# A change to a kernel

A Trainium2 kernel in Tile. Each change is traced through the code before it is run; then its result is given, and at the end why.

## The inputs

From the reference program:

~~~python
D_MODEL = 2048
BATCH = 1
SEQ = 1024
DEPTH = 1
PLE_DIM = 256
D_MIX = D_MODEL
D_GLA = D_MIX // 2
D_SB = D_MIX - D_GLA
GLA_HEADS = 4
GLA_DK = (D_GLA // 2) // GLA_HEADS
GLA_DV = D_GLA // GLA_HEADS
GLA_GATE_RANK = 16
GLA_TAU = 16.0
GLA_CHUNK = 64
SB_HEADS = 8
SB_DH = D_SB // SB_HEADS
SB_BLOCK = 128
EPS = 1e-6
GLA_QK = GLA_HEADS * GLA_DK
SPLITS = [GLA_QK, GLA_QK, D_GLA, D_GLA, GLA_GATE_RANK, D_SB, D_SB, D_SB, D_SB]
D_IN = sum(SPLITS)
kernel_name = "hybrid_gla_stickbreaking_parallel_heads"
_drawn_inputs = setup_inputs
def setup_inputs(seed: int = 0) -> dict:
    key = jax.random.key(seed)
    ks = jax.random.split(key, 12)
    f32 = jnp.float32
    x = jax.random.normal(ks[0], (BATCH, SEQ, D_MODEL), f32)
    p = jax.random.normal(ks[1], (DEPTH, BATCH, SEQ, PLE_DIM), f32)
    g_pre = 1.0 + 0.02 * jax.random.normal(ks[2], (DEPTH, D_MODEL), f32)
    w_in = jax.random.normal(ks[3], (DEPTH, D_MODEL, D_IN), f32) * D_MODEL ** -0.5
    w_a2 = jax.random.normal(ks[4], (DEPTH, GLA_GATE_RANK, GLA_QK), f32) * GLA_GATE_RANK ** -0.5
    b_a = 0.1 * jax.random.normal(ks[5], (DEPTH, GLA_QK), f32)
    g_gla_head = 1.0 + 0.02 * jax.random.normal(ks[6], (DEPTH, GLA_DV), f32)
    w_out = jax.random.normal(ks[7], (DEPTH, D_MIX, D_MODEL), f32) * D_MIX ** -0.5
    g_post = 1.0 + 0.02 * jax.random.normal(ks[8], (DEPTH, D_MODEL), f32)
    w_ple_gate = jax.random.normal(ks[9], (DEPTH, D_MODEL, D_MODEL), f32) * D_MODEL ** -0.5
    b_ple_gate = 0.02 * jax.random.normal(ks[10], (DEPTH, D_MODEL), f32)
    w_ple_proj = jax.random.normal(ks[11], (DEPTH, PLE_DIM, D_MODEL), f32) * PLE_DIM ** -0.5
    return {"x": x, "p": p, "g_pre": g_pre, "w_in": w_in, "w_a2": w_a2, "b_a": b_a,
            "g_gla_head": g_gla_head, "w_out": w_out, "g_post": g_post,
            "w_ple_gate": w_ple_gate, "b_ple_gate": b_ple_gate, "w_ple_proj": w_ple_proj}
def setup_inputs(seed=0):
    import zlib
    import numpy as np
    out = dict(_drawn_inputs(seed))
    spreads = {}
    factors = {}
    for name, (base, spread) in spreads.items():
        noise = np.random.default_rng([zlib.crc32(name.encode()), seed]).standard_normal(out[name].shape)
        drawn = base * np.exp(spread * noise) if base else spread * noise
        out[name] = __import__('jax').numpy.asarray(drawn.astype(out[name].dtype))
    for name, factor in factors.items():
        out[name] = (out[name] * factor).astype(out[name].dtype)
    return out
~~~

## The kernel

This version passes the check below. Parts that the changes do not touch are left out, as marked.

~~~python
from collections import deque
import functools
import heapq
import itertools
import numpy as np
import concourse.bass as bass
from concourse import mybir
from concourse._compat import with_exitstack
F32 = mybir.dt.float32
F32R = mybir.dt.float32r
U8 = mybir.dt.uint8
U16 = mybir.dt.uint16
QT = 256
AF = mybir.ActivationFunctionType
ALU = mybir.AluOpType
P = 128
D = 2048
T = 1024
HT = 512
KT = D // P
HALVES = (0, 1)
GLA_HEADS = 4
SB_HEADS = 8
DK = 128
TAU = 16.0
EPS = 1e-6
PLE = 256
LEVELS = (64, 32, 16, 8, 4, 2, 1)
OFF_GQ, OFF_GK, OFF_GV, OFF_GG, OFF_LR = 0, 512, 1024, 2048, 3072
OFF_SQ, OFF_SK, OFF_SV, OFF_SG = 3088, 4112, 5136, 6160
def unit_offsets():
    offs = []
    for h in range(GLA_HEADS):
        offs += [OFF_GK + P * h, OFF_GQ + P * h, OFF_GV + 2 * P * h, OFF_GV + 2 * P * h + P]
    for h in range(SB_HEADS):
        offs += [OFF_SK + P * h, OFF_SQ + P * h, OFF_SV + P * h]
    return offs
RATE_GLA = 1.0
W0, W1, WT = 3, 7, (1, 3, 2, 2, 2, 2, 3, 0)
RATE_SB = 0.9
W3 = 4
V_MID, V_END, VW = ("X", "X"), ("E", "E"), 3
L1, L2, PERIOD = 8, 8, 5
W = 2 * HT
KP = KT // 2
LAG = 10
RATE_BG = 0.5
RATE_TAIL = 1.1
LAST_11 = 4
PACE_QKV, PACE_TAIL = 15, 4
@with_exitstack
def layer(ctx, tc, xT, w_in, w_gate, w_lr, w_a2, b_a, g_pre, g_head, w_out, g_post,
          w_g, b_g, w_p, pT, ident, masks, sel_in, out):
    nc = tc.nc
    V, A, G, PE = nc.vector, nc.scalar, nc.gpsimd, nc.tensor
    dma = nc.sync.dma_start
    dma2 = nc.sync.dma_start
    const = ctx.enter_context(tc.tile_pool(name="const", bufs=1))
    def gap(pool, n):
        pool.tile([P, n // 4], F32, name=f"gap{len(gaps)}")
        gaps.append(n)
    gaps = []
    gap(const, 128)
    act = ctx.enter_context(tc.tile_pool(name="act", bufs=1))
    top = ctx.enter_context(tc.tile_pool(name="top", bufs=1, side="right"))
    gap(top, 224)
    w_open = tc.tile_pool(name="w", bufs=4, side="right")
    wpool = w_open.__enter__()
    dram = ctx.enter_context(tc.tile_pool(name="dram", bufs=1, space=bass.MemoryType.DRAM))
    psum = ctx.enter_context(tc.tile_pool(name="psum", bufs=1, space=bass.MemoryType.PSUM))
    serial = [0]
    def nm(base):
        serial[0] += 1
        return f"{base}_{serial[0]}"
    def ps(tag):
        bufs = {"dn": 4, "z": 2, "t": 1, "o": 1}[tag]
        return psum.tile([P, HT], F32, tag=tag, name=nm(tag), bufs=bufs)
    def load_const(ap, dt=F32):
        t = const.tile(list(ap.shape), dt, name=nm("c"))
        dma(t, ap)
        return t
    def mm(o, lhsT, rhs, start, stop):
        PE.matmul(o, lhsT, rhs, start=start, stop=stop)
    def f(t):
        return t.bitcast(F32)
    A.preload_act_table_set("natural_log_exp_and_others")
    gpre_s = const.tile(list(g_pre.shape), F32, name=nm("c"))
    G.dma_start(gpre_s, g_pre)
    gap(const, 192)
    ones_r = const.tile([P, P], F32R, name="ones_r")
    def split(hi, lo, src, eng=None):
        A.activation(hi, src, AF.Copy)
        (eng or V).tensor_tensor(lo, src, f(hi), op=ALU.subtract)
    def raw_tile():
        return wpool.tile([P, HT], F32, tag="raw", name=nm("raw"), bufs=2)
# ... lines 96 to 98 left out
    def wload(src):
        n = src.shape[-1]
        with tc.high_priority(offset=700):
            raw = new_raw[turn_raw[0] % len(new_raw)]()
            turn_raw[0] += 1
            hi = wpool.tile([P, HT], F32R, tag="hi", name=nm("hi"))
            lo = wpool.tile([P, HT], F32R, tag="lo", name=nm("lo"))
            dma(raw[:, :n], src)
            split(hi[:, :n], lo[:, :n], raw[:, :n], lo_eng[turn_raw[0] % len(lo_eng)])
        return hi, lo
    def act_wide(hf, kp):
        return (act.tile([P, W], F32R, tag=f"h{hf}_{kp}", name=nm("ah")),
                act.tile([P, W], F32R, tag=f"l{hf}_{kp}", name=nm("al")))
    def part(t, k):
        return t[:, (k % 2) * HT:(k % 2 + 1) * HT]
    def front(t):
        return t[:, :QT]
    def back(t):
        return t[:, QT:][:, ::-1]
    def mixed(out, a, b, fn):
        fn(out[:, :QT], front(a), front(b))
        fn(out[:, QT:], back(a), back(b))
    def times(out, a, b):
        V.tensor_tensor(out, a, b, op=ALU.mult)
    def parts(pairs):
        return [tuple(part(t, i) for t in pair) for pair in pairs for i in range(2)]
    def dense(wsrc, acts, halves, evac):
# ... lines 126 to 138 left out
        for hf in halves:
# ... lines 140 to 142 left out
    urgent, jobs, beside = deque(), deque(), deque()
    rate = [0.0, 0.0]
    pace = [0, PACE_QKV]
    def advance(queue):
        while queue:
            if next(queue[0], None) is not None:
                return True
            queue.popleft()
        return False
    def step():
        advance(urgent)
        pace[0] += 1
        if pace[0] % pace[1] == 0:
            advance(beside)
        rate[0] += rate[1]
        while rate[0] >= 1.0:
            rate[0] -= 1.0
            advance(jobs)
    def column_sums(z, src, hi, lo):
        split(hi, lo, src)
        mm(z, ones_r, hi, True, False)
        mm(z, ones_r, lo, False, True)
    def rsqrt_mean(acc, n, dst, new):
        z = ps("z")
        column_sums(z, acc, new(F32R), new(F32R))
        a, y, t = new(), new(), new()
        V.tensor_scalar(a, z, 1.0 / n, EPS, op0=ALU.mult, op1=ALU.add)
        A.activation(y, a, AF.Ln)
        A.activation(y, y, AF.Exp, scale=-0.5)
        V.tensor_tensor(t, y, y, op=ALU.mult)
        V.tensor_tensor(t, t, a, op=ALU.mult)
        V.tensor_scalar(t, t, -0.5, 1.5, op0=ALU.mult, op1=ALU.add)
        V.tensor_tensor(dst, y, t, op=ALU.mult)
    def new_rstd(hf):
        return const.tile([P, HT], F32, tag=f"rstd{hf}", name=nm("rstd"))
    rstd = {}
    def U(n):
        return [w_in[n, q] for q in range(4)]
# ... lines 181 to 185 left out
    with tc.tile_pool(name="start", bufs=1) as sp:
        ones = sp.tile([P, P], F32, name="ones")
# ... lines 188 to 190 left out
        for _ in range(14):
            mm(warm[:, :P], ones, ones, True, True)
        lr_raw = sp.tile([P, KT, 16], F32, name="lr_raw")
        lr_w = sp.tile([P, KT, 32], F32, name="lr_w")
# ... lines 195 to 197 left out
        def square(hf, k, raw):
            if k == 0:
                acc[hf] = new_rstd(hf)
                A.activation(acc[hf], raw, AF.Square)
                return
            sq = sp.tile([P, HT], F32, tag=f"sq{hf}", name=nm("sq"), bufs=2)
            A.activation(sq, raw, AF.Square)
            V.tensor_tensor(acc[hf], sq, acc[hf], op=ALU.add)
        def three(n, hf, k, w):
            ah, al = x_act[hf][k]
            (hi, lo), sl = w[n], slice(k % 4 * P, (k % 4 + 1) * P)
            mm(first[n][hf], hi[:, sl], ah, k == 0, False)
            mm(first[n][hf], lo[:, sl], ah, False, False)
            mm(first[n][hf], hi[:, sl], al, False, k == KT - 1)
        for q in range(4):
            w = [wload(w_in[n, q]) for n in range(2)]
            for kk in range(4):
                k = 4 * q + kk
                for hf in HALVES:
                    raw = sp.tile([P, HT], F32, tag="xraw", name=nm("xraw"), bufs=20)
# ... lines 218 to 242 left out
        for hf in HALVES:
            for k in range(KT - 4, KT):
                three(1, hf, k, w)
        idn, gpost_s, bg_s, ba_s, ghead_s = (load_const(a) for a in (ident, g_post, b_g, b_a, g_head))
# ... lines 247 to 249 left out
    o_d = [[dram.tile([P, W], F32, name=f"o_d{kp}_{hf}") for kp in range(KP)] for hf in HALVES]
    og_d = [[dram.tile([P, W], F32, name=f"og_d{n}_{hf}") for n in range(KP)] for hf in HALVES]
    keep = ctx.enter_context(tc.tile_pool(name="keep", bufs=1, reuse_waits="tile"))
    with tc.tile_pool(name="att", bufs=1, reuse_waits="tile") as ap:
        BUFS = {"u": 12, "E": 2, "X": 2, "s": 2, "q": 1, "v": 1, "b": 1, "st": 2, "o": 1, "eb": 4}
        GLA_BUFS = {"a2": 1, "a2c": 2, "sg": 1, "lr": 1, "kt": 1, "o2": 1, "mask": 1}
        SB_BUFS = {"E2": 2, "s2": 2, "X2": 1}
        own = [tc.tile_pool(name="gla", bufs=1, reuse_waits="tile")]
        own.append(own[0].__enter__())
        def to_sb():
            own[0].__exit__(None, None, None)
            own[0] = tc.tile_pool(name="sb", bufs=1, reuse_waits="tile")
            own[1] = own[0].__enter__()
        def at(tag, shape=(P, HT), dt=F32):
            pool, bufs = (ap, BUFS[tag]) if tag in BUFS else (own[1], {**GLA_BUFS, **SB_BUFS}[tag])
            return pool.tile(list(shape), dt, tag=tag, name=nm(tag), bufs=bufs)
# ... lines 266 to 268 left out
        mask_s = at("mask", (P, 8 * QT), U8)
# ... lines 270 to 274 left out
        pick = const.tile([P, 4], F32, name="pick")
        gap(const, 224)
        V.tensor_copy(pick, sel[:, P:P + 4])
        def evac_plain(dst, scale=None, paired=True):
            def scaled(out, a, b):
                V.scalar_tensor_tensor(out, a, scale, b, op0=ALU.mult, op1=ALU.mult)
            def go(hf, p):
                dst[hf] = at("u")
                fn = times if scale is None else scaled
                if paired:
                    mixed(dst[hf], p, rstd[hf], fn)
                else:
                    fn(dst[hf], p, rstd[hf])
            return go
        def evac_turned(dst, parts):
            def go(hf, p):
                vt = at("v")
                if parts == 1:
                    mixed(vt, p, rstd[hf], times)
                    dst[hf] = at("u")
                else:
                    times(vt, p, rstd[hf])
                    dst[hf] = (at("u", dt=F32R), at("u", dt=F32R))
                urgent.append(turn(vt, dst[hf], parts))
            return go
        def turn_by_dma(src, n, mid, tag):
            pl = at(mid, (P, 2 * n), U16)
            A.activation(pl.rearrange("p (two n) -> p two n", two=2),
                         src.bitcast(U16)[:, :2 * n].rearrange("p (n two) -> p two n", two=2), AF.Copy)
            tt = at(tag, (P, 2 * n), U16)
            nc.sync.dma_start(tt.rearrange("p (c t) -> p c t", t=P), pl, transpose=True)
            return tt.rearrange("p (two c t) -> p two c t", two=2, t=P)
        def turn(vt, dst, parts):
            w = turn_by_dma(vt, HT, V_MID[parts - 1], V_END[parts - 1])
            for _ in range(VW):
                yield 1
            full = dst if parts == 1 else at("o")
            V.tensor_copy(full.bitcast(U16).rearrange("p (c t two) -> p two c t", c=4, two=2), w)
            if parts == 2:
                split(*dst, full)
            yield 1
        def view(t, start, *dims):
            return bass.AP(t.tensor, t.offset + start, [t.ap[0]] + [list(d) for d in dims])
        def keys(t, hl):
            return view(t, 0, (QT + hl, 2), (2 * hl, P // hl), (1, hl))
        def queries(t, hl):
            return view(t, hl, (QT - hl, 2), (2 * hl, P // hl), (1, hl))
        def four(t):
            return t.rearrange("p (s c t) -> p s c t", s=2, t=P)
        def ch(t, c):
            return t[:, c * P:(c + 1) * P]
        gate_w = {}
        def gates(h):
            if h == GLA_HEADS:
                return
            a2, a2h = at("a2", (P, P)), at("X", (P, P), F32R)
            dma2(a2, w_a2[:, h * P:(h + 1) * P])
            split(a2h, a2, a2)
            V.tensor_scalar(a2, a2, pick[:, 1:2], None, op0=ALU.mult)
            V.scalar_tensor_tensor(a2, f(a2h), pick[:, 0:1], a2, op0=ALU.mult, op1=ALU.add)
            a2c = [at("a2c", (P, P), F32R) for _ in HALVES]
            for hf in HALVES:
                V.tensor_scalar(a2c[hf], a2, pick[:, 2 + hf:3 + hf], None, op0=ALU.mult)
            gate_w[h] = a2c
        def gla(h, kp, qp, vp):
# ... lines 340 to 345 left out
            for hf in HALVES:
# ... lines 347 to 373 left out
                for _ in range(W0):
                    yield 1
                def factors(hl):
                    ref = view(b, hl - 1, (QT + 1, 2), (2 * hl, P // hl), (0, hl))
                    e = at("E")
                    V.tensor_tensor(keys(e, hl), ref, keys(b, hl), op=ALU.subtract)
                    V.tensor_tensor(queries(e, hl), queries(b, hl), ref, op=ALU.subtract)
                    A.activation(e, e, AF.Exp, scale=1.0 / TAU)
                    x = at("X")
                    times(view(x, 0, (hl, 2), (2 * hl, P // hl), (1, hl)), keys(e, hl), keys(k, hl))
                    times(x[:, QT:].rearrange("p (s n h) -> p s n h", s=2, h=hl), queries(e, hl), queries(q, hl))
                    return x
                def put(li, z):
                    hl = LEVELS[li]
                    m = mask_s[:, QT * li:QT * (li + 1)]
                    V.copy_predicated(queries(sc, hl), *(t.rearrange("p (s n h) -> p s n h", s=2, h=hl)
                                                         for t in (m, z[:, :QT])))
                def level(li, x):
                    z = ps("z")
                    to, moving = (t.rearrange("p (s j m) -> p s j m", s=2, j=2) for t in (z[:, :QT], x[:, QT:]))
                    for j in range(2):
                        mm(to[:, :, j], ch(x, j), moving[:, :, j], True, True)
                    put(li, z)
                def sums(src):
                    n = src.shape[-1]
                    hi, lo = at("X", dt=F32R), at("E", dt=F32R)
                    split(hi[:, :n], lo[:, :n], src)
                    return hi[:, :n], lo[:, :n]
                def add_up(hi, lo):
                    n = hi.shape[-1]
                    z = ps("z")
                    mm(z[:, :n], ones_r, hi, True, False)
                    mm(z[:, :n], ones_r, lo, False, True)
                    return z
                def prep_diag():
                    e = at("E")
                    V.tensor_tensor(e, k, q, op=ALU.mult)
                    return sums(e)
                def put_diag(x):
                    c4 = "p (c t) -> p c t"
                    V.copy_predicated(sc.rearrange(c4, c=4),
                                      mask_s[:, 7 * QT:7 * QT + P].rearrange(c4, c=1).to_broadcast([P, 4, P]),
                                      add_up(*x).rearrange(c4, c=4))
                def prep_one():
                    e = at("E", (P, QT))
                    e4 = e.rearrange("p (s n h) -> p s n h", s=2, h=1)
                    V.tensor_tensor(e4, queries(b, 1), keys(b, 1), op=ALU.subtract)
                    A.activation(e, e, AF.Exp, scale=1.0 / TAU)
                    times(e4, e4, keys(k, 1))
                    times(e4, e4, queries(q, 1))
                    return sums(e)
                terms = [(prep_diag, put_diag)]
                for li in range(6):
                    terms.append((functools.partial(factors, LEVELS[li]), functools.partial(level, li)))
                terms.append((prep_one, lambda x: put(6, add_up(*x))))
                def turn_keys():
                    tp = ps("t")
                    for c in range(4):
                        PE.transpose(ch(tp, c), ch(ke, c), idn)
                    ket = at("kt")
                    A.activation(ket, tp, AF.Copy)
                    return ket
                def states(chunks):
                    ds = ps("t")
                    todo = [c for c in chunks if (hf, c) != (1, 2)]
                    for i, c in enumerate(todo):
                        for dv in range(2):
                            mm(ch(ds, 2 * i + dv), ch(ket, c), ch(vp[dv][hf], c), True, True)
                    for i, c in enumerate(todo):
                        S, d = at(next(state_tags), (P, 256)), ds[:, 256 * i:256 * i + 256]
                        if Ss[-1] is None:
                            A.activation(S, d, AF.Copy)
                        else:
                            V.scalar_tensor_tensor(S, Ss[-1], eb[:, c:c + 1], d, op0=ALU.mult, op1=ALU.add)
                        Ss.append(S)
                xs = [terms[0][0]()]
                for _ in range(W1):
                    yield 1
                for i in range(len(terms)):
                    if i + 1 < len(terms):
                        xs.append(terms[i + 1][0]())
                    for _ in range(WT[i]):
                        yield 1
                    if i == 0:
                        ket = turn_keys()
                    terms[i][1](xs[i])
                    if i == 4:
                        states((0, 1))
                yield 1
                ot = (at("o"), at("o2"))
                for pr in range(2):
                    op = ps("o").rearrange("p (v t) -> p v t", v=2)
                    for c in ((0, 1), (3, 2))[pr]:
                        S = Ss.pop(0)
                        for dv in range(2):
                            reg = ch(op[:, dv], c % 2)
                            mm(reg, ch(vp[dv][hf], c), ch(sc, c), True, S is None)
                            if S is not None:
                                mm(reg, ch(S, dv), ch(qe, c), False, True)
                    if pr == 0:
                        states((3, 2))
# ... lines 475 to 494 left out
        def sb():
# ... lines 496 to 498 left out
            def pause(n):
                for _ in range(n):
                    tick[0] += 1
                    while later and later[0][0] <= tick[0]:
                        heapq.heappop(later)[2]()
                    yield 1
            def at_tick(t, fn):
                heapq.heappush(later, (tick[0] + t, len(order), fn))
                order.append(0)
# ... lines 508 to 510 left out
            for h in range(SB_HEADS):
# ... lines 512 to 522 left out
                def query(hf, qi):
                    if (hf, qi) not in qs and qi < 4:
                        t = at("st", (P, 256), F32R)
                        split(t[:, :P], t[:, P:], ch(qp[hf], qi))
                        qs[hf, qi] = t
                    return qs.get((hf, qi))
                def scores(hf, qi, c0):
                    S = (4 * hf + qi + 1) * P
# ... lines 531 to 557 left out
                    return turn_by_dma(sg, n, "X2", tag), n
                def turned(out, g, parts):
                    wt = at("v")
                    to = wt.bitcast(U16).rearrange("p (i j t two) -> p two i j t", i=2, j=2, two=2)
                    n = 0
                    for j, (w, wn) in enumerate(parts):
                        m = min(2, wn // P - 2 * g)
                        if m > 0:
                            V.tensor_copy(to[:, :, :m, j], w[:, :, 2 * g:2 * g + m])
                            n = max(n, 256 * (m - 1) + P * (j + 1))
                    wh, wl = at("s", dt=F32R), at("s2", dt=F32R)
                    split(wh[:, :n], wl[:, :n], wt[:, :n])
                    out.extend((wh, wl, n))
                def values(h, vp, accum, item, g, last, w):
                    hf, pr, c0 = item
                    if hf not in accum:
# ... lines 574 to 607 left out
        def norm_first(hf):
            for _ in range(8 if hf == 0 else 1):
                yield 1
            tags = iter("ssEEv")
            rsqrt_mean(acc[hf], D, acc[hf], lambda dt=F32: at(next(tags), dt=dt))
            rstd[hf] = acc[hf]
            for i in range(2):
                t = heads[0][i][hf]
                times(t[:, :QT], t[:, :QT], front(rstd[hf]))
                times(t[:, QT:], t[:, QT:], back(rstd[hf]))
        def low_rank(hf):
            rows, rest = slice(64 * hf, 64 * hf + 64), slice(64 * hf + 32, 64 * hf + 64)
            t, hi, lo = at("v"), at("s", dt=F32R), at("s", dt=F32R)
            mixed(t, lr_ps[hf], rstd[hf], times)
            split(hi, lo, t)
            for _ in range(W3):
                yield 1
            z = ps("z")
            mm(z, sel_r, hi, True, False)
            mm(z, sel_r, lo, False, True)
            A.activation(lrT[rows], z[rows], AF.Copy)
            V.tensor_tensor(lrT[rest], z[rest], f(lrT[rest]), op=ALU.subtract)
        sx_d = {n: [dram.tile([P, W], F32, name=f"{n}x_d{i}") for i in range(4)] for n in ("S1", "S2", "S3", "S4")}
        def x_sums():
            def x_part(hf, k):
                t = at("u")
                dma2(t, part(xT[hf, k // 2], k))
                return t
            def keep(name, k, t):
                dma2(part(sx_d[name][k // 2], k), t)
# ... lines 638 to 687 left out
        u1_d = dram.tile([P, W], F32, name="u1_d")
        c11_d = [dram.tile([P, W], F32, name=f"c11_d{i}") for i in range(4)]
        g_sets = {"S1": [], "S2": []}
        def x_set(name, hf):
            def load(k):
                t = at("u")
                dma2(t, part(sx_d[name][k // 2], k))
                return t
            ahead_2 = [load(0), load(1)]
            yield 1
            for k in range(8):
                if k % 2 == 0:
                    wides = act_wide(hf, k // 2)
                pair = tuple(part(x, k) for x in wides)
                split(*pair, ahead_2.pop(0))
                g_sets[name].append(pair)
                if k + 2 < 8:
                    ahead_2.append(load(k + 2))
                yield 1
        def small_product(a, src, evac):
            p = ps("dn")
            for q in range(2):
                hi, lo = wload(part(src, q))
                for kk in range(4):
                    k = 4 * q + kk
                    sl = slice(kk * P, (kk + 1) * P)
                    ah, al = a[k]
                    mm(p, hi[:, sl], ah, k == 0, False)
                    mm(p, lo[:, sl], ah, False, False)
                    mm(p, hi[:, sl], al, False, k == 7)
                    if k % 2:
                        step()
            with tc.high_priority(offset=300):
                evac(p)
        u1_s = {}
        def keep_u1(j):
            def go(p):
                if j < 6:
                    if j % 2 == 0:
                        u1_s[j // 2] = keep.tile([P, W], F32, tag="ar", name=nm("ar"), bufs=3)
                    A.activation(part(u1_s[j // 2], j), p, AF.Copy)
                    return
                u1_s[j] = at("u")
                A.activation(u1_s[j], p, AF.Copy)
                dma2(part(u1_d, j), u1_s[j])
            return go
        def keep_11(j, new):
            def go(p):
                t = new()
                V.tensor_tensor(t, p, part(u1_s[j // 2], j) if j < 6 else u1_s[j], op=ALU.add)
                dma2(part(c11_d[j // 2], j), t)
            return go
        while beside:
            advance(beside)
        rate[1], pace[1] = RATE_TAIL, PACE_TAIL
        beside.append(x_set("S2", 1))
        for j in range(8):
            small_product(x_act[0][:8], w_gate[0, 0, j], keep_u1(j))
        while beside:
            advance(beside)
        beside.append(x_set("S1", 0))
        pace[1] = 2
        order_11 = (6, 7, 0, 1, 2, 3, 4, 5)
        for j in order_11[:8 - LAST_11]:
            small_product(x_act[0][8:], w_gate[1, 0, j], keep_11(j, lambda: at("u")))
        while urgent or jobs or beside:
            advance(beside)
            advance(urgent) or advance(jobs)
        own[0].__exit__(None, None, None)
    mp = ctx.enter_context(tc.tile_pool(name="mix", bufs=1, reuse_waits="tile"))
    late = [None]
    def mt(tag, bufs, n=W, dt=F32, name=None):
        pool = keep if tag == "ar" else mp if tag in ("wr", "wh", "wl", "cw") else late[0]
        return pool.tile([P, n], dt, tag=tag, name=nm(name or tag), bufs=bufs)
    cw = {}
    def at_cw(j):
        if j % 2 == 0:
            cw[0] = mt("cw", 1)
        return part(cw[0], j)
    for j in order_11[8 - LAST_11:]:
        small_product(x_act[0][8:], w_gate[1, 0, j], keep_11(j, lambda: at_cw(j)))
    w_open.__exit__(None, None, None)
    late[0] = ctx.enter_context(tc.tile_pool(name="late", bufs=1, reuse_waits="tile", side="right"))
    if True:
        slots = [[(1, kp) for kp in range(4, 8)], [(1, kp) for kp in range(4)], [(0, kp) for kp in range(4)]]
        def drams(name, n):
            return [dram.tile([P, W], F32, name=f"{name}{i}") for i in range(n)]
        def state(which):
            return [act.tile([P, W], F32, tag=f"{which}0_{kp}", name=nm("st")) for kp in range(4, 8)]
        def to_slot(s, i, raw):
            pair = act_wide(*slots[s][i])
            split(*pair, raw)
            return pair
        spare = itertools.cycle((("ar", 3), ("ar", 3), ("ar", 3), ("cw", 1)))
        def staged(src):
            t = mt(*next(spare))
            dma2(t, src)
            return t
        def job(gen):
            jobs.append(gen)
        def drain():
            while jobs:
                advance(jobs)
        def add(dst, a, b):
            V.tensor_tensor(dst, a, b, op=ALU.add)
        def sub(dst, a, b):
            V.tensor_tensor(dst, a, b, op=ALU.subtract)
        def wload2(src):
            raw = mt("wr", 5)
            dma(raw, src)
            return raw
        def wsplit(raw):
            hi, lo = mt("wh", 3, dt=F32R), mt("wl", 3, dt=F32R)
            split(hi, lo, raw)
            return hi, lo
        ahead = functools.partial(tc.high_priority, offset=700)
        soon = functools.partial(tc.high_priority, offset=300)
        def product(a, w, mid=None, at=4):
            p = ps("dn")
            hi, lo = w
            for k in range(8):
                sl = slice(k * P, (k + 1) * P)
                ah, al = a[k]
                mm(p, hi[:, sl], ah, k == 0, False)
                mm(p, lo[:, sl], ah, False, False)
                mm(p, hi[:, sl], al, False, k == 7)
                if mid and k == at:
                    mid()
                step()
            return p
        st_u, st_v = state("h"), state("l")
        def u(j):
            return part(st_u[j // 2], j)
        def v(j):
            return part(st_v[j // 2], j)
        sets = {}
        def fill(name, slot, make):
            pairs = []
            for i in range(4):
                raw = make(i)
                yield 1
                pairs.append(to_slot(slot, i, raw))
                yield 1
            sets[name], sets[name + " pairs"] = parts(pairs), pairs
        def plain(src):
            return lambda i: staged(src[i])
        def both(a, b, op):
            def make(i):
                x, y = staged(a[i]), staged(b[i])
                op(x, x, y)
                return x
            return make
        def sums_12():
            s1, s2 = [], []
            for i in range(4):
                a, b = staged(og_d[1][i]), staged(og_d[1][i + 4])
                add(a, a, b)
                hi, lo = sets["A11 pairs"][i]
                add(b, f(hi), f(lo))
                sub(b, b, a)
                dma2(s2_d[i], b)
                yield 1
                s2.append(to_slot(1, i, b))
                yield 1
                s1.append(to_slot(2, i, a))
                yield 1
            sets["S1"], sets["S2"] = parts(s1), parts(s2)
        rate[1] = RATE_BG
        m_d, s2_d, t2_d, t3_d = drams("m_d", 4), drams("s2_d", 4), drams("t2_d", 8), drams("t3_d", 8)
        c_d = [drams(f"c{hf}_d", KP) for hf in HALVES]
        h_d = [drams(f"h{hf}_d", KP) for hf in HALVES]
        squared = {}
        def squares(hf, c):
            if hf not in squared:
                squared[hf] = mt("acc", 1)
                A.activation(squared[hf], c, AF.Square)
                return
            sq = mt("sq", 1)
            A.activation(sq, c, AF.Square)
            add(squared[hf], sq, squared[hf])
        r = {}
        def norm(hf):
            with tc.high_priority(offset=600):
# ... lines 871 to 883 left out
                V.tensor_tensor(t, s0, t, op=ALU.mult)
        def stream(hf, kp, c):
            x = staged(xT[hf, kp])
            for n in (2 * kp, 2 * kp + 1):
                V.scalar_tensor_tensor(part(c, n), part(c, n), gpost_s[:, n:n + 1], r[hf],
                                       op0=ALU.mult, op1=ALU.mult)
            add(c, c, x)
            dma2(h_d[hf][kp], c)
            yield 1
        wide = {}
        def gate(n, hf, p, other):
            key = n // 8, hf
            if n % 2 == 0:
                wide[key] = mt("ev", 3)
            z = wide[key]
            with soon():
                add(part(z, n), p, other)
            if n % 2 == 0:
                return
            finish(z, hf, n // 2)
        def finish(z, hf, kp):
            o, g = staged(o_d[hf][kp]), mt("sq", 1)
            z3 = z.rearrange("p (a t) -> p a t", a=2)
            V.tensor_tensor(z3, z3, rstd[hf].rearrange("p (o t) -> p o t", o=1).to_broadcast([P, 2, HT]),
                            op=ALU.mult)
            A.activation(g, z, AF.Silu)
            V.tensor_tensor(z, g, o, op=ALU.mult)
            dma2(og_d[hf][kp], z)
        def gates_11():
            for i in range(4):
                finish(staged(c11_d[i]), 0, i)
                yield 1
# ... lines 916 to 959 left out
        st_u, st_v = state("h"), state("l")
        job(sums_12())
        for j in range(8):
            with ahead():
# ... lines 964 to 967 left out
                if j % 2:
                    A.dma_start(m_d[j // 2], st_u[j // 2])
        drain()
        job(fill("S3", 0, both(og_d[1], og_d[0], sub)))
        for j in range(8):
            with ahead():
                b11, t1, t2 = (wload2(w_out[kh, nh, j]) for kh, nh in ((0, 0), (0, 1), (1, 1)))
                sub(t1, t1, b11)
                sub(t2, t1, t2)
                w2, w1 = wsplit(t2), wsplit(t1)
                add(b11, b11, t2)
                dma2(t2_d[j], t2)
                dma2(t3_d[j], b11)
            p = product(sets["S2"], w2)
            with soon():
# ... lines 983 to 989 left out
        for j in range(8):
            with ahead():
                w = wsplit(wload2(t3_d[j]))
            p = product(sets["S3"], w)
            with soon():
                if j % 2 == 0:
                    c = mt("ev", 3)
                add(part(c, j), p, v(j))
                add(u(j), p, u(j))
                if j % 2:
                    dma2(c_d[1][4 + j // 2], c)
                    squares(1, c)
        drain()
        job(fill("S4", 0, both(og_d[0][4:], s2_d, add)))
        for j in range(8):
            with ahead():
                t4, t2 = wload2(w_out[1, 0, j]), wload2(t2_d[j])
# ... lines 1007 to 1013 left out
        drain()
        def stream_1(half, slot):
            pairs = []
            for i in range(4):
                c = staged(c_d[1][4 + i]) if half else st_u[i]
                yield from stream(1, 4 * half + i, c)
                pairs.append(to_slot(slot, i, c))
                yield 1
            sets[half] = parts(pairs)
# ... lines 1023 to 1046 left out
        p_act, pw, res, pw_tags = {}, {}, {}, itertools.cycle("ztzo")
        def load_p(hf):
            raw = staged(pT[hf])
            hi, lo = mt("sq", 1, dt=F32R, name="ph"), mt("acc", 1, dt=F32R, name="pl")
            split(hi, lo, raw)
            p_act[hf] = parts([(hi, lo)])
        turns = [(j, 1) for j in range(16)] + [(n, 0) for j in range(8) for n in (8 + j, j)]
        w_ready = {}
        def prepare(i):
            if i < len(turns) and turns[i] not in w_ready:
                with ahead():
                    wr, wh, wl = mt("pr", 2, 256), mt("ph", 2, 256, F32R), mt("pl", 2, 256, F32R)
                    dma2(wr, w_p[turns[i][0]])
                    split(wh, wl, wr)
                w_ready[turns[i]] = wh, wl
        def embed(n, hf):
            def go():
                if hf not in p_act:
                    load_p(hf)
                i = turns.index((n, hf))
                prepare(i)
                prepare(i + 1)
                wh, wl = w_ready[n, hf]
                z = ps(next(pw_tags))
                for k in range(2):
                    sl = slice(k * P, (k + 1) * P)
                    ah, al = p_act[hf][k]
                    mm(z, wh[:, sl], ah, k == 0, False)
                    mm(z, wl[:, sl], ah, False, False)
                    mm(z, wh[:, sl], al, False, k == 1)
                pw[n, hf] = z
                prepare(i + 2)
            return go
        def gated(n, hf, p, other, last=False):
            key = n // 8, hf
            if n % 2 == 0:
                wide[key] = mt("ev", 3)
                res[key] = staged(h_d[hf][n // 2])
            t, h = part(wide[key], n), res[key]
            add(t, p, other)
            g = mt("g", 1, HT)
            A.activation(g, t, AF.Sigmoid, bias=bg_s[:, n:n + 1])
            V.tensor_tensor(t, pw.pop((n, hf)), g, op=ALU.mult)
            if last:
                add(t, t, part(h, n))
                dma2(part(out[hf, n // 2], n), t)
            elif n % 2:
                add(wide[key], wide[key], h)
                dma2(out[hf, n // 2], wide[key])
        def stream_0():
            norm(0)
            load_p(1)
            s2 = []
            for i in range(4):
                c = staged(c_d[0][i])
                yield from stream(0, i, c)
                yield from stream(0, i + 4, st_v[i])
                a = staged(h_d[1][i])
                add(st_v[i], st_v[i], c)
                sub(a, a, st_v[i])
                yield 1
                s2.append(to_slot(0, i, a))
                yield 1
            sets["S2"], sets["pairs2"] = parts(s2), s2
# ... lines 1111 to 1117 left out
        drain()
        job(fill("S1", 1, lambda i: st_v[i]))
        for j in range(8):
            with ahead():
                w = wsplit(wload2(w_g[1, 0, j]))
            p = product(sets[1], w, embed(j, 1))
            with soon():
                gated(j, 1, p, u(j))
        drain()
        def make_4(i):
            a = staged(h_d[1][4 + i])
            for t in sets["pairs2"][i]:
                add(a, a, f(t))
            return a
        t2_d = drams("u2_d", 8)
        st_v = state("l")
        job(fill("S4", 2, make_4))
        for j in range(8):
            with ahead():
                b11, t1, t2 = (wload2(w_g[kh, nh, j]) for kh, nh in ((0, 0), (0, 1), (1, 1)))
                sub(t1, t1, b11)
                sub(t2, t1, t2)
                w2, w1 = wsplit(t2), wsplit(t1)
                dma2(t2_d[j], t2)
            p = product(sets["S2"], w2)
            with soon():
                add(u(j), p, u(j))
            p = product(sets["S1"], w1)
            with soon():
                add(v(j), p, u(j))
        drain()
        job(fill("S3", 0, both(h_d[0], h_d[1], sub)))
        job(fill("A22", 1, plain(h_d[0][4:])))
        for j in range(8):
            with ahead():
                w = wsplit(wload2(w_g[1, 1, j]))
            p = product(sets["S4"], w, embed(8 + j, 1))
            with soon():
                gated(8 + j, 1, p, v(j))
        drain()
        for j in range(8):
            with ahead():
# ... lines 1160 to 1162 left out
                w3, w4 = wsplit(t3), wsplit(t4)
            p = product(sets["S3"], w3, embed(8 + j, 0), at=6 if j == 0 else 4)
            with soon():
                gated(8 + j, 0, p, v(j))
                add(u(j), p, u(j))
            p = product(sets["A22"], w4, embed(j, 0))
            with soon():
                gated(j, 0, p, u(j), last=j >= 6)
def units(w):
    n = w.shape[1] // P
    w = w.reshape(4, 4, P, n, P)
    return np.ascontiguousarray(w.transpose(3, 0, 2, 1, 4)).reshape(n, 4, P, 4 * P)
def quarters(w):
    w = w.reshape(2, 8, P, 2, 8, P)
    return np.ascontiguousarray(w.transpose(0, 3, 4, 2, 1, 5)).reshape(2, 2, 8, P, 8 * P)
def columns(v):
    return np.ascontiguousarray(v.reshape(-1, P).T)
def kernel(x, p, g_pre, w_in, w_a2, b_a, g_gla_head, w_out, g_post, w_ple_gate, b_ple_gate,
# ... lines 1181 to 1184 left out
    def c(a):
        return np.ascontiguousarray(np.asarray(a))
    def tokens(a):
        k = a.shape[1] // P
        return c(a.T.reshape(k // 2, 2, P, 2, HT).transpose(3, 0, 2, 1, 4)).reshape(2, k // 2, P, W)
# ... lines 1190 to 1197 left out
    for li, hl in enumerate(LEVELS):
        m = (j[:, None] // (2 * hl) == j // (2 * hl)) & (j[:, None] % (2 * hl) < hl) & (j % (2 * hl) >= hl)
        hi = (j % (2 * hl) >= hl).nonzero()[0]
# ... lines 1201 to 1224 left out
    args = {n: nc.dram_tensor(n, a.shape, mybir.dt.from_np(a.dtype), kind="ExternalInput").ap()
            for n, a in ins.items()}
    out = nc.dram_tensor("out", (2, KP, P, W), F32, kind="ExternalOutput").ap()
# ... lines 1228 to 1234 left out
~~~

## The check

Each version is built for the chip and then run in the instruction-level simulator with its race detector on. The run must end, and the outputs must be finite and agree with the reference within bounds. A version can fail by a data race, a semaphore race, a deadlock, NaN or inf, wrong values, a read of memory that it has not written, or a refusal by the build. The simulator fills memory that was never written with NaN and refuses most reads of bytes that still belong to an earlier tile. Tile gives a tile its slot at its first write; tiles of one tag take their slots in the order in which the code first writes them, while other ready work may be reordered; a deadlock over slots is found when the kernel is built. The race detector takes semaphore waits and drains, with what follows from them, as order. Queue order serves between TensorE's matmuls and transposes, except in the row-tile case below; on another engine it does not order a compute instruction's write after an earlier compute instruction's read, whatever the distance. It also counts as data races, when nothing orders them, two engines on one PSUM bank and 32-partition quadrant, reads included; two matmuls from different row tiles of one tiling mode into one bank and quadrant; and two Pool instructions in which different Q7 cores both read or both write the same 16 partitions, the cores being counted from each operand's start partition. A wait on an engine's compute instruction covers its earlier compute instructions. Most reads of SBUF or PSUM bytes last written under another tensor's name are refused, padding included.

## Change 1, to the kernel above

~~~diff
--- before.py
+++ after.py
@@ -36,7 +36,7 @@
         offs += [OFF_SK + P * h, OFF_SQ + P * h, OFF_SV + P * h]
     return offs
 RATE_GLA = 1.0
-W0, W1, WT = 3, 7, (1, 3, 2, 2, 2, 2, 3, 0)
+W0, W1, W2, W4 = 3, 8, (2, 2, 2, 2, 2, 3), 2
 RATE_SB = 0.9
 W3 = 4
 V_MID, V_END, VW = ("X", "X"), ("E", "E"), 3
@@ -394,26 +394,23 @@
                     for j in range(2):
                         mm(to[:, :, j], ch(x, j), moving[:, :, j], True, True)
                     put(li, z)
-                def sums(src):
-                    n = src.shape[-1]
-                    hi, lo = at("X", dt=F32R), at("E", dt=F32R)
-                    split(hi[:, :n], lo[:, :n], src)
-                    return hi[:, :n], lo[:, :n]
-                def add_up(hi, lo):
-                    n = hi.shape[-1]
+                def by_rows(e, n, m):
                     z = ps("z")
-                    mm(z[:, :n], ones_r, hi, True, False)
-                    mm(z[:, :n], ones_r, lo, False, True)
-                    return z
+                    rows = [slice(32 * g, 32 * g + 32) for g in range(4)]
+                    for g, r in enumerate(rows):
+                        PE.matmul(z[r, :4 * n].rearrange("p (c t) -> p c t", c=4), f(ones_r)[:, :32],
+                                  view(e, n * g, (m, 4), (1, n)), start=True, stop=True,
+                                  tile_position=(0, 32 * g))
+                    return [(r, z[r, :4 * n]) for r in rows]
                 def prep_diag():
                     e = at("E")
                     V.tensor_tensor(e, k, q, op=ALU.mult)
-                    return sums(e)
-                def put_diag(x):
-                    c4 = "p (c t) -> p c t"
-                    V.copy_predicated(sc.rearrange(c4, c=4),
-                                      mask_s[:, 7 * QT:7 * QT + P].rearrange(c4, c=1).to_broadcast([P, 4, P]),
-                                      add_up(*x).rearrange(c4, c=4))
+                    return e
+                def put_diag(e):
+                    for g, (r, z) in enumerate(by_rows(e, 32, P)):
+                        m = mask_s[r, 7 * QT + 32 * g:7 * QT + 32 * g + 32].rearrange("p (c t) -> p c t", c=1)
+                        V.copy_predicated(view(sc[r], 32 * g, (P, 4), (1, 32)), m.to_broadcast([32, 4, 32]),
+                                          z.rearrange("p (c t) -> p c t", c=4))
                 def prep_one():
                     e = at("E", (P, QT))
                     e4 = e.rearrange("p (s n h) -> p s n h", s=2, h=1)
@@ -421,11 +418,12 @@
                     A.activation(e, e, AF.Exp, scale=1.0 / TAU)
                     times(e4, e4, keys(k, 1))
                     times(e4, e4, queries(q, 1))
-                    return sums(e)
-                terms = [(prep_diag, put_diag)]
-                for li in range(6):
-                    terms.append((functools.partial(factors, LEVELS[li]), functools.partial(level, li)))
-                terms.append((prep_one, lambda x: put(6, add_up(*x))))
+                    return e
+                def put_one(e):
+                    for g, (r, z) in enumerate(by_rows(e, 16, 64)):
+                        V.copy_predicated(view(sc[r], 32 * g + 1, (QT - 1, 2), (P, 2), (2, 16)),
+                                          view(mask_s[r], 6 * QT + 16 * g, (P, 2), (64, 2), (1, 16)),
+                                          z.rearrange("p (s c t) -> p s c t", s=2, c=2))
                 def turn_keys():
                     tp = ps("t")
                     for c in range(4):
@@ -446,20 +444,22 @@
                         else:
                             V.scalar_tensor_tensor(S, Ss[-1], eb[:, c:c + 1], d, op0=ALU.mult, op1=ALU.add)
                         Ss.append(S)
-                xs = [terms[0][0]()]
+                diag, xs = prep_diag(), factors(LEVELS[0])
                 for _ in range(W1):
                     yield 1
-                for i in range(len(terms)):
-                    if i + 1 < len(terms):
-                        xs.append(terms[i + 1][0]())
-                    for _ in range(WT[i]):
+                for i in range(6):
+                    x, xs = xs, factors(LEVELS[i + 1]) if i < 5 else prep_one()
+                    for _ in range(W2[i]):
                         yield 1
                     if i == 0:
                         ket = turn_keys()
-                    terms[i][1](xs[i])
-                    if i == 4:
+                        put_diag(diag)
+                    level(i, x)
+                    if i == 3:
                         states((0, 1))
-                yield 1
+                put_one(xs)
+                for _ in range(W4):
+                    yield 1
                 ot = (at("o"), at("o2"))
                 for pr in range(2):
                     op = ps("o").rearrange("p (v t) -> p v t", v=2)
@@ -745,8 +745,6 @@
             small_product(x_act[0][:8], w_gate[0, 0, j], keep_u1(j))
         while beside:
             advance(beside)
-        beside.append(x_set("S1", 0))
-        pace[1] = 2
         order_11 = (6, 7, 0, 1, 2, 3, 4, 5)
         for j in order_11[:8 - LAST_11]:
             small_product(x_act[0][8:], w_gate[1, 0, j], keep_11(j, lambda: at("u")))
@@ -764,8 +762,26 @@
         if j % 2 == 0:
             cw[0] = mt("cw", 1)
         return part(cw[0], j)
+    def x_set_wide(name, hf):
+        def load(kp):
+            t = mt("wr", 5)
+            dma2(t, sx_d[name][kp])
+            return t
+        ready = load(0)
+        yield 1
+        for kp in range(4):
+            now, ready = ready, load(kp + 1) if kp < 3 else None
+            yield 1
+            wides = act_wide(hf, kp)
+            split(*wides, now)
+            g_sets[name] += parts([wides])
+            yield 1
+    beside.append(x_set_wide("S1", 0))
+    pace[1] = 1
     for j in order_11[8 - LAST_11:]:
         small_product(x_act[0][8:], w_gate[1, 0, j], keep_11(j, lambda: at_cw(j)))
+    while beside:
+        advance(beside)
     w_open.__exit__(None, None, None)
     late[0] = ctx.enter_context(tc.tile_pool(name="late", bufs=1, reuse_waits="tile", side="right"))
     if True:
@@ -821,26 +837,33 @@
         def v(j):
             return part(st_v[j // 2], j)
         sets = {}
-        def fill(name, slot, make):
+        def fill(name, slot, load, join=None):
             pairs = []
+            ready = load(0)
+            yield 1
             for i in range(4):
-                raw = make(i)
-                yield 1
-                pairs.append(to_slot(slot, i, raw))
+                now, ready = ready, load(i + 1) if i < 3 else None
+                yield 1
+                if join:
+                    now = join(*now)
+                    yield 1
+                pairs.append(to_slot(slot, i, now))
                 yield 1
             sets[name], sets[name + " pairs"] = parts(pairs), pairs
         def plain(src):
             return lambda i: staged(src[i])
         def both(a, b, op):
-            def make(i):
-                x, y = staged(a[i]), staged(b[i])
+            def join(x, y):
                 op(x, x, y)
                 return x
-            return make
+            return lambda i: (staged(a[i]), staged(b[i])), join
         def sums_12():
             s1, s2 = [], []
+            ready = staged(og_d[1][0]), staged(og_d[1][4])
+            yield 1
             for i in range(4):
-                a, b = staged(og_d[1][i]), staged(og_d[1][i + 4])
+                (a, b), ready = ready, i < 3 and (staged(og_d[1][i + 1]), staged(og_d[1][i + 5]))
+                yield 1
                 add(a, a, b)
                 hi, lo = sets["A11 pairs"][i]
                 add(b, f(hi), f(lo))
@@ -968,7 +991,7 @@
                 if j % 2:
                     A.dma_start(m_d[j // 2], st_u[j // 2])
         drain()
-        job(fill("S3", 0, both(og_d[1], og_d[0], sub)))
+        job(fill("S3", 0, *both(og_d[1], og_d[0], sub)))
         for j in range(8):
             with ahead():
                 b11, t1, t2 = (wload2(w_out[kh, nh, j]) for kh, nh in ((0, 0), (0, 1), (1, 1)))
@@ -1000,7 +1023,7 @@
                     dma2(c_d[1][4 + j // 2], c)
                     squares(1, c)
         drain()
-        job(fill("S4", 0, both(og_d[0][4:], s2_d, add)))
+        job(fill("S4", 0, *both(og_d[0][4:], s2_d, add)))
         for j in range(8):
             with ahead():
                 t4, t2 = wload2(w_out[1, 0, j]), wload2(t2_d[j])
@@ -1083,14 +1106,18 @@
                 wide[key] = mt("ev", 3)
                 res[key] = staged(h_d[hf][n // 2])
             t, h = part(wide[key], n), res[key]
-            add(t, p, other)
             g = mt("g", 1, HT)
-            A.activation(g, t, AF.Sigmoid, bias=bg_s[:, n:n + 1])
-            V.tensor_tensor(t, pw.pop((n, hf)), g, op=ALU.mult)
-            if last:
-                add(t, t, part(h, n))
-                dma2(part(out[hf, n // 2], n), t)
-            elif n % 2:
+            e = pw.pop((n, hf))
+            pieces = [slice(i * QT, (i + 1) * QT) for i in range(2)] if last == 2 else [slice(0, HT)]
+            for c in pieces:
+                add(t[:, c], p[:, c], other[:, c])
+                A.activation(g[:, c], t[:, c], AF.Sigmoid, bias=bg_s[:, n:n + 1])
+            for i, c in enumerate(pieces):
+                V.tensor_tensor(t[:, c], e[:, c], g[:, c], op=ALU.mult)
+                if last:
+                    add(t[:, c], t[:, c], part(h, n)[:, c])
+                    (A.dma_start if i else dma2)(part(out[hf, n // 2], n)[:, c], t[:, c])
+            if n % 2 and not last:
                 add(wide[key], wide[key], h)
                 dma2(out[hf, n // 2], wide[key])
         def stream_0():
@@ -1125,13 +1152,14 @@
                 gated(j, 1, p, u(j))
         drain()
         def make_4(i):
-            a = staged(h_d[1][4 + i])
+            return staged(h_d[1][4 + i]), i
+        def join_4(a, i):
             for t in sets["pairs2"][i]:
                 add(a, a, f(t))
             return a
         t2_d = drams("u2_d", 8)
         st_v = state("l")
-        job(fill("S4", 2, make_4))
+        job(fill("S4", 2, make_4, join_4))
         for j in range(8):
             with ahead():
                 b11, t1, t2 = (wload2(w_g[kh, nh, j]) for kh, nh in ((0, 0), (0, 1), (1, 1)))
@@ -1146,7 +1174,7 @@
             with soon():
                 add(v(j), p, u(j))
         drain()
-        job(fill("S3", 0, both(h_d[0], h_d[1], sub)))
+        job(fill("S3", 0, *both(h_d[0], h_d[1], sub)))
         job(fill("A22", 1, plain(h_d[0][4:])))
         for j in range(8):
             with ahead():
@@ -1167,7 +1195,7 @@
                 add(u(j), p, u(j))
             p = product(sets["A22"], w4, embed(j, 0))
             with soon():
-                gated(j, 0, p, u(j), last=j >= 6)
+                gated(j, 0, p, u(j), last=max(j - 5, 0))
 def units(w):
     n = w.shape[1] // P
     w = w.reshape(4, 4, P, n, P)
~~~

### Trace

1. Hunks in order.
- Constants: W1 8, W2, W4 replace WT; yield counts only.
- `by_rows`, `put_diag`: column-tiled fp32 matmuls into a "z" PSUM tile, stationary `f(ones_r)[:, :32]`; `sums`/`add_up` removed; predicated copies per quadrant into `sc`.
- `put_one`: same, n=16, m=64.
- Level loop: `diag` and `xs` made first; tags "E" (bufs 2), "X" (bufs 2).
- `x_set("S1", 0)` removed; `x_set_wide` added, tag "wr" (5), act tags h0_kp/l0_kp.
- `fill`, `both`, `sums_12`: loads one trip ahead through `staged` (tags "ar" 3, "cw" 1).
- `gated`: last trip in two 256-column pieces; one store on the ACT queue.
- `make_4`/`join_4`, the star calls, `last=max(j - 5, 0)`.

2. `by_rows` indices. Diagonal: `view(e, 32g, (128,4), (1,32))`, g=3 ends at 96+384+31=511 of 512. Output z[32g:32g+32, :128], tile position (0, 32g) equals the output's start partition. All four share row tile 0 and write different quadrants; the Trainium skill, "PSUM — Partial Sum Buffer", allows column tiles in one bank. Each has start=True on its own quadrant. For `put_one`: `view(e, 16g, (64,4), (1,16))` ends at 48+192+15=255 of 256. Destination offsets 32g+1+255s+128c+2i: s=0 gives the odd columns, s=1 gives 256+even, as `queries(sc, 1)` does; the largest is 97+255+128+30=510. Mask: 6·QT+16g+128s+64c+i matches the old "p (s n h)" layout with n=64c+16g+i. Mask, z and sc slices all start at partition 32g. `ones_r` keeps its tensor name under `f`. Indices agree.

3. "E" slots in `gla`: can they deadlock? Write order: E1=`diag`, E2=factors(64), E3=factors(32) on trip 0, before `put_diag(diag)`. E3 needs E1 or E2 free. E2's last readers are the two `times` into X1, which precede E3 and need only a free "X" slot. So E2 is released and E3 takes its slot while E1 is held. X1, X2 fill both "X" slots; `level(0)` frees X1 before factors(16) on trip 1 writes X3. Trip 5: `prep_one` takes an "E"; `put_one` frees it. Interleaved `turn` takes "X"/"E" too; `low_rank` and `norm_first` use lines partly left out, so the yields cannot be aligned. Within `gla` alone the cycle does not close.

4. `x_set_wide`. Four `small_product` calls give 4 steps each, 16 steps at pace 1; the generator yields 1+8=9 times, and `while beside` drains. It overwrites h0_0..3, while the running products read `x_act[0][8:]`, which are kp 4..7. At most two "wr" tiles of 5 live. `sx_d["S1"]` is written in `x_sums`, finished by `while beside` earlier. `at_cw` uses "cw" alone. Disjoint tags close this.

5. `spare` cycles ar, ar, ar, cw: total capacity 4 tiles, and any four consecutive `staged` calls hold three "ar" and one "cw". A fifth call has the tag of the first of them or needs a fourth "ar". So a fifth staged tile can be written only after an earlier one of its tag is released.

6. `sums_12` by hand, calls numbered s1.. (phase unknown, result independent for ar counts). Start: s1,s2. Trip 0: s3,s4 loaded; four live, which fits; s1,s2 consumed by `to_slot`. Trip 1: s5,s6 need slots; s1,s2 have all readers already written in the code, dependent on slots 1 and 2 act tags and on the earlier `A11 pairs`. s5..: live set s3..s6 is four consecutive calls, fits. Trip 3 loads nothing. It fits exactly if the main loop stages nothing; lines 964 to 967 are left out.

7. `fill("S3", 0, *both(og_d[1], og_d[0], sub))` and `fill("S4", ...)` over w_out: same pattern, four consecutive live; `y` dies at `join`, `x` at `to_slot`. The printed main-loop lines use `wload2`, "ev" and `squares`, none staged. `to_slot(0, ...)` needs the earlier set in slot 0 released, which was read in the previous loop. Fits.

8. `fill("S4", 2, make_4, join_4)`: two live, main loop stages nothing. `fill("S1", 1, lambda i: st_v[i])` stages nothing. Fine.

9. `fill("S3", 0, *both(h_d[0], h_d[1], sub))` runs beside the loop calling `gated(8 + j, 1, p, v(j))`, which does `res[key] = staged(h_d[hf][n // 2])` on even n and holds it until `add(wide[key], wide[key], h)` on the next odd n. RATE_BG 0.5 and 8 steps per product give 4 advances per product (`drain` leaves the rate fraction at 0 or 0.5; four either way).
- j=0: advance 1 loads s1,s2; advance 2 loads s3,s4; advance 3 joins (s2 dies); advance 4 `to_slot(0,0,s1)`. `gated(8)` stages s5=h, held to the end of j=1.
- j=1: advance 5 is trip 1: loads s6,s7. Advance 6 joins s3,s4; advance 7 `to_slot` s3; advance 8, trip 2: loads s8,s9. Then `gated(9)` releases s5.
At advance 5 the code has s3..s7 live: five tiles. Is this a deadlock? s7 needs a slot that s3 or s4 frees; their join and split are written later but depend only on s3, s4 data, already loaded. The question is whether Tile can run them while the DMA of s7 waits; it reorders other ready work, while first writes within one tag stay ordered. The DMA simply waits for the release.

10. Follow each tag. If s3 and s7 are "cw": s7 waits for `to_slot` of s3, which needs join(s3,s4) and act slot h1_5; none depends on s7. If s5 and s9 are "cw": s9 waits for `gated(9)`, needing product j=1, weights and `embed`; these depend on "wr", "pr", set S4 in slot 2, not on s9. DMAs written after s9 on the sync queue (`prepare`, later `wload2`) are other tags and can be ordered ahead. For "ar", each new tile needs one of three freed; every reader depends only on earlier staged tiles. Dependence always runs to lower s numbers, so no cycle forms. `fill("A22")` follows with two live and the same structure. The five-live moment is a stall, correcting the suspicion of step 9.

11. `gated`, last=2 (j=7): adds and sigmoids for both pieces, then multiplies; p and e are PSUM tiles read only by VectorE, one PSUM input each. `g` pieces are disjoint. j=6 gives last=1, one full piece on `dma2`; j≤5 gives 0, and odd n stores the wide tile. `h` for j=7 is `res[key]` staged at j=6. The ACT-queue store is a plain HWDGE copy, disjoint columns. All of `out[0,3]` is written.

12. Weighing. No fault is certain. Riskiest: the `diag` tile holding one of two "E" slots over W1+W2[0] yields while interleaved `turn` needs "E" and "X"; `times(...)` into X1 directly after E2 frees the second slot. Next, the five-live staging, closed by readers depending only on earlier tiles. The fp32 column-tiled matmul is a residual build risk. A pass is forecast.

Verdict before the run: it passes the check (chance of passing: 62 in 100).

### Result

The version passed the check.

## Why change 1 passed

A near version read memory that it had not written, or went out of bounds:

~~~text
RuntimeError: Attempt to read data for psum tensor z_248_1305 (id: 22) accessed memory that's potentially conflicting with
  - z_184_939 (line 77, id: 15)
~~~

From that version to this one:

~~~diff
--- before.py
+++ after.py
@@ -395,9 +395,12 @@
                         mm(to[:, :, j], ch(x, j), moving[:, :, j], True, True)
                     put(li, z)
-                def by_rows(z, e, *dims):
-                    step = dims[-1][0] * dims[-1][1]
-                    for g in range(4):
-                        PE.matmul(view(z[32 * g:32 * g + 32], step * g, *dims), f(ones_r)[:, :32],
-                                  view(e, step * g, *dims), start=True, stop=True, tile_position=(0, 32 * g))
+                def by_rows(e, n, m):
+                    z = ps("z")
+                    rows = [slice(32 * g, 32 * g + 32) for g in range(4)]
+                    for g, r in enumerate(rows):
+                        PE.matmul(z[r, :4 * n].rearrange("p (c t) -> p c t", c=4), f(ones_r)[:, :32],
+                                  view(e, n * g, (m, 4), (1, n)), start=True, stop=True,
+                                  tile_position=(0, 32 * g))
+                    return [(r, z[r, :4 * n]) for r in rows]
                 def prep_diag():
                     e = at("E")
@@ -405,10 +408,8 @@
                     return e
                 def put_diag(e):
-                    c4 = "p (c t) -> p c t"
-                    z = ps("z")
-                    by_rows(z, e, (P, 4), (1, 32))
-                    V.copy_predicated(sc.rearrange(c4, c=4),
-                                      mask_s[:, 7 * QT:7 * QT + P].rearrange(c4, c=1).to_broadcast([P, 4, P]),
-                                      z.rearrange(c4, c=4))
+                    for g, (r, z) in enumerate(by_rows(e, 32, P)):
+                        m = mask_s[r, 7 * QT + 32 * g:7 * QT + 32 * g + 32].rearrange("p (c t) -> p c t", c=1)
+                        V.copy_predicated(view(sc[r], 32 * g, (P, 4), (1, 32)), m.to_broadcast([32, 4, 32]),
+                                          z.rearrange("p (c t) -> p c t", c=4))
                 def prep_one():
                     e = at("E", (P, QT))
@@ -420,7 +421,8 @@
                     return e
                 def put_one(e):
-                    z = ps("z")
-                    by_rows(z, e, (64, 4), (1, 16))
-                    put(6, z)
+                    for g, (r, z) in enumerate(by_rows(e, 16, 64)):
+                        V.copy_predicated(view(sc[r], 32 * g + 1, (QT - 1, 2), (P, 2), (2, 16)),
+                                          view(mask_s[r], 6 * QT + 16 * g, (P, 2), (64, 2), (1, 16)),
+                                          z.rearrange("p (s c t) -> p s c t", s=2, c=2))
                 def turn_keys():
                     tp = ps("t")
~~~

The easiest place to break is the new `by_rows`. Its four column-tiled matmuls fill only part of a fresh "z" tile: `z[r, :4 * n]` is 32 partitions by 128 columns for the diagonal and 32 by 64 for `put_one`. The line that keeps it right is `return [(r, z[r, :4 * n]) for r in rows]`. Each `copy_predicated` then reads exactly the block that one matmul wrote.

The near version wrote `view(z[32 * g:32 * g + 32], step * g, *dims)`, which is 128 of 512 columns per quadrant. It then read `z.rearrange(c4, c=4)`, all 512. In `put_one` it wrote 64 columns and `put(6, z)` read `z[:, :QT]`, 256 columns. The mask would likely discard those columns (its values are left out), but the operand still names them.

Tag "z" has 2 slots, so the unwritten bytes belong to an earlier tile. The message reports a read of `z_248_1305` conflicting with `z_184_939`. It does not name the reader; `put_diag` comes first and is likely.

The rule comes from the check: most reads of bytes last written under another tensor's name are refused. The same full-width reads stood in the original kernel, where `add_up` wrote `z[:, :n]` on all 128 partitions. The pass settles nothing about the chip (not run).

The trace in hindsight. The forecast was right. Step 2 decided it through the `by_rows` indices (511, 255 and 510 recount), but it never stated that the read of z equals the written block. Step 12 ranked the "E" slots riskiest instead. Step 5 holds, but its "or needs a fourth" case is redundant: the fifth call always repeats the first call's tag. Step 6 rested on left-out lines. Step 3 left the alignment with `turn` open. Step 10 assumed that Tile reorders sync-queue DMAs. Step 4 used left-out lines for `sx_d`. Step 9's "0 or 0.5" is unsupported: the printed `drain` does not touch `rate`, and `RATE_TAIL = 1.1` was added to it earlier; eight steps of 0.5 still give four advances from any fraction. The result settles the slot doubts and the build of the fp32 column-tiled matmul.

To carry over. When a change makes matmuls write only part of a reused PSUM tile, compare per quadrant the columns written with the columns that every later operand names, including those of a predicated copy.
